# A change to a kernel

A Trainium2 kernel in raw Bass. Each change is traced through the code before it is run; then its result is given, and at the end why.

## The inputs

From the reference program:

~~~python
D_MODEL = 1024
BATCH = 1
SEQ = 1024
DEPTH = 1
DEC_BATCH = 8
DEC_SEQ = 4
PAST_LEN = 8192
PAGE_SIZE = 128
BRANCH_WIDTH = D_MODEL // 2
N_BRANCHES = 3
CONV_A_WIDTH = 31
CONV_A_GROUPS = 8
SGU_CHUNK = 128
SGU_HEADS = 8
CONV_C_WIDTH = 3
N_GROUPS = 4
EXPERTS_PER_GROUP = 8
N_EXPERTS = N_GROUPS * EXPERTS_PER_GROUP
TOP_K = 2
D_FF_EXPERT = D_MODEL // 2
MOE_BLOCK = 128
IN_COLS = 7 * BRANCH_WIDTH + N_BRANCHES * D_MODEL
EPS = 1e-6
kernel_name = "hybrid_conv_sgu_shortconv_hmoe_step"
_drawn_inputs = setup_inputs
def setup_inputs(seed: int = 0) -> dict:
    key = jax.random.key(seed)
    k = jax.random.split(key, 30)
    L, D, W, E, F = DEPTH, D_MODEL, BRANCH_WIDTH, N_EXPERTS, D_FF_EXPERT
    f32 = jnp.float32
    def nrm(i, shape, s):
        return jax.random.normal(k[i], shape, f32) * s
    return {
        "x_prompt": nrm(0, (BATCH, SEQ, D), 1.0),
        "x_sample": nrm(1, (DEC_BATCH, DEC_SEQ, D), 1.0),
        "c_prompt": nrm(2, (BATCH, D), 1.0),
        "c_sample": nrm(3, (DEC_BATCH, D), 1.0),
        "state_conv_a": nrm(4, (L, DEC_BATCH, CONV_A_WIDTH - 1, W), 0.5),
        "state_conv_c": nrm(5, (L, DEC_BATCH, CONV_C_WIDTH - 1, W), 1.0),
        "norm1_g": 1.0 + nrm(6, (L, D), 0.02),
        "norm2_g": 1.0 + nrm(7, (L, D), 0.02),
        "w_ada": nrm(8, (L, D, 6 * D), 0.3 * D ** -0.5),
        "b_ada": nrm(9, (L, 6 * D), 0.02),
        "w_in": nrm(10, (L, D, IN_COLS), D ** -0.5),
        "a_dw_w": nrm(11, (L, CONV_A_WIDTH, W), CONV_A_WIDTH ** -0.5),
        "a_dw_b": nrm(12, (L, W), 0.02),
        "a_norm_g": 1.0 + nrm(13, (L, W), 0.02),
        "a_norm_b": nrm(14, (L, W), 0.02),
        "b_norm_g": 1.0 + nrm(15, (L, W), 0.02),
        "b_norm_b": nrm(16, (L, W), 0.02),
        "b_spatial_w": nrm(17, (L, SGU_HEADS, SGU_CHUNK, SGU_CHUNK), SGU_CHUNK ** -0.5),
        "b_spatial_b": 1.0 + nrm(18, (L, SGU_HEADS, SGU_CHUNK), 0.02),
        "c_conv_w": nrm(19, (L, CONV_C_WIDTH, W), CONV_C_WIDTH ** -0.5),
        "w_branch": nrm(20, (L, N_BRANCHES, W, D), W ** -0.5),
        "w_out": nrm(21, (L, D, D), D ** -0.5),
        "w_router_g": nrm(22, (L, D, N_GROUPS), D ** -0.5),
        "b_router_g": nrm(23, (L, N_GROUPS), 0.01),
        "w_router_e": nrm(24, (L, D, E), D ** -0.5),
        "b_router_e": nrm(25, (L, E), 0.01),
        "w1": nrm(26, (L, E, D, F), D ** -0.5),
        "w3": nrm(27, (L, E, D, F), D ** -0.5),
        "w2": nrm(28, (L, E, F, D), F ** -0.5),
        "final_norm_g": 1.0 + nrm(29, (D,), 0.02),
    }
def setup_inputs(seed=0):
    import zlib
    import numpy as np
    out = dict(_drawn_inputs(seed))
    spreads = {}
    factors = {'norm2_g': 6.913,
     'a_dw_b': 8.0,
     'a_norm_g': 8.0,
     'a_norm_b': 8.0,
     'b_norm_g': 2.907,
     'b_norm_b': 2.8,
     'b_spatial_b': 8.0,
     'b_router_g': 8.0,
     'b_router_e': 8.0,
     'final_norm_g': 2.92}
    for name, (base, spread) in spreads.items():
        noise = np.random.default_rng([zlib.crc32(name.encode()), seed]).standard_normal(out[name].shape)
        drawn = base * np.exp(spread * noise) if base else spread * noise
        out[name] = __import__('jax').numpy.asarray(drawn.astype(out[name].dtype))
    for name, factor in factors.items():
        out[name] = (out[name] * factor).astype(out[name].dtype)
    return out
~~~

## The kernel

This version passes the check below. Parts that the changes do not touch are left out, as marked.

~~~python
import numpy as np
import concourse.bass as bass
from concourse import mybir
from contextlib import ExitStack
F32 = mybir.dt.float32
F32R = mybir.dt.float32r
BF16 = mybir.dt.bfloat16
I32 = mybir.dt.int32
U32 = mybir.dt.uint32
ALU = mybir.AluOpType
ACT = mybir.ActivationFunctionType
AX = mybir.AxisListType
P = 128
D = 1024
KD = D // P
W = D // 2
CW = W // P
SEQ, NS, TS = 1024, 8, 4
SMP = NS * TS
HALF = SEQ // 2
PT = HALF // P
TOK = SEQ + SMP
NT = 2 * PT + 1
KA, KC = 31, 3
HA, HC = KA - 1, KC - 1
HEADS = 8
NE, NG, EG, FF = 32, 4, 8, 512
NR = NG + NE
KF = FF // P
# ... lines 30 to 34 left out
BIG = 3.0e38
TPAD = 2048
NBLK = 9
OOB = 4 * TPAD - 1
# ... lines 39 to 48 left out
NI = O0 + KD
# ... lines 50 to 54 left out
PAR_B, PAR_G, PAR_S, PAR_H = KA + KC, KA + KC + 1, KA + KC + 2, KA + KC + 3
N_PAR = 10
# ... lines 57 to 64 stand in the diff
          b_spatial_b, c_conv_w, w_branch, w_out, w_router_g, b_router_g, w_router_e, b_router_e,
          w1, w3, w2, final_norm_g, y_prompt, y_sample, new_a_prompt, new_c_prompt, new_a_sample,
          new_c_sample, new_v_sample):
    ctx = ExitStack()
    with ctx:
        def sem(name):
            return ctx.enter_context(nc.semaphore(name))
# ... lines 72 to 77 left out
        base = (nc.sbuf_base + 31) // 32 * 32
        top = [base]
        size_of = {F32: 4, F32R: 4, BF16: 2, I32: 4, U32: 4}
        def at(name, shape, dt, offset):
            n = int(np.prod(shape[1:])) * size_of[dt]
            return nc.alloc_sbuf_tensor_at(name, shape, dt, offset=offset), offset + (n + 31) // 32 * 32
        def sb(name, shape, dt=F32):
            t, top[0] = at(name, shape, dt, top[0])
            return t
# ... lines 87 to 100 stand in the diff
        trif = sb("trif", [NE, NE])
# ... lines 102 to 108 left out
        macc_at = top[0]
        macc_lo, _ = at("macc_lo", [P, KD, TM], F32R, macc_at)
        macc = sb("macc", [P, KD, TM])
        act1_at = top[0]
        act1_hi = sb("act1_hi", [P, CW, TM], F32R)
        act1_lo = sb("act1_lo", [P, CW, TM], F32R)
        act1_end = top[0]
# ... lines 116 to 120 left out
        xres, xres_end = at("xres", [P, PT + 1, D], F32, ures_at)
# ... lines 122 to 131 left out
        vT_at = top[0]
# ... lines 133 to 139 left out
        ot_at = top[0]
        ot = [sb(f"ot{s}", [P, TM]) for s in range(2)]
        ot_end = top[0]
# ... lines 143 to 165 left out
        ssq2 = sb("ssq2", [P, NT])
# ... lines 167 to 169 left out
        r2y = sb("r2y", [P, NT])
# ... lines 171 to 190 stand in the diff
        assert o <= act1_at
        ada_u, o = at("ada_u", [P, KD, 512], F32, ures_at)
        assert o <= xres_end
        crow, o = at("crow", [9, D], F32, act1_at)
# ... lines 195 to 224 left out
        gap_at = o
        assert o <= whi_at
        x1a, _ = at("x1a", [P, NT - 1, D], F32, whi_at)
# ... lines 228 to 232 left out
        ohr_at = o
# ... lines 234 to 241 left out
        assert o <= whi_at
# ... lines 243 to 252 stand in the diff
        i8 = sb("i8", [P, NT, 8], U32)
        gif = sb("gif", [P, NT])
        ohg = sb("ohg", [P, NT, NG])
        em = sb("em", [P, NT, NE])
        ef = sb("ef", [P, NT, 2])
        oh = sb("oh", [P, 2, NT, NE])
        ohs = sb("ohs", [P, NT, NE], BF16)
        rk = sb("rk", [P, 2, NT])
        dsti = sb("dsti", [P, 2, NT], I32)
        wk = sb("wk", [P, 2, NT])
        gd = sb("gd", [P, NT, NG])
        gsum = sb("gsum", [P, NT])
        tb0 = sb("tb0", [P, NE], I32)
        tok0 = sb("tok0", [P, NE], I32)
        xcol = sb("xcol", [P, 1], I32)
        xtok = sb("xtok", [P, 1], I32)
        cnt = sb("cnt", [NE, 1])
        need = sb("need", [NE, NBLK - 1])
        posn = sb("posn", [NE, NBLK - 1])
        rowc = sb("rowc", [NE, 1])
# ... lines 273 to 279 stand in the diff
        ft = sb("ft", [P, NT])
        assert top[0] <= nc.sbuf_usable_end, top[0] - nc.sbuf_usable_end
# ... lines 282 to 291 left out
        consts = sem("consts")
# ... lines 293 to 298 left out
        q_ready = [sem(f"q_ready{s}") for s in range(2)]
        q_free = [sem(f"q_free{s}") for s in range(2)]
        z_free = [sem(f"z_free{s}") for s in range(2)]
        whi_ok, wlo_ok = sem("whi_ok"), sem("wlo_ok")
        item_mm = sem("item_mm")
        x_sq, x_n = sem("x_sq"), sem("x_n")
# ... lines 305 to 315 left out
        x1_sq = sem("x1_sq")
# ... lines 317 to 322 stand in the diff
        def zv(s, g):
# ... lines 324 to 326 left out
        def chunk(t, i):
            return t[:, i, :] if isinstance(i, int) else \
                t[:, bass.ds(i, 1), :].rearrange("p o t -> p (o t)")
        def zparts(s, g):
            return [(z[s][:, 0, 0:HALF], 0, HALF)] if g == 0 else \
                [(z[s][:, 0, 0:H2], 0, H2), (z[s][:, 1, 0:HALF - H2], H2, HALF)]
        def zsample(s):
            return z[s][:, 1, HALF - H2:H2]
        def halves(g):
            return [(0, 0, HALF)] if g == 0 else [(0, 0, H2), (1, H2, TM)]
        def seqs(ap):
            return ap.rearrange("p (n t) -> p n t", n=NS)
        def item_no(g, u, s):
            return NI * g + 2 * u + s
# ... lines 341 to 348 left out
        QFILL, QUSE, qn, qf = {}, {}, [0, 0], [0, 0]
        def use(s, *name):
            QFILL[name], QUSE[name] = (s, qn[s]), (s, qf[s])
            qn[s] += 1
            qf[s] += name[0] not in ("ada", "rows")
# ... lines 354 to 361 left out
        for g in range(2):
# ... lines 363 to 371 left out
            for c in range(CW):
                use(c % 2, "mu", g, c)
            use(1, "var", g)
            for c in range(CW):
                use(c % 2, "bc", g, c)
            if g == 0:
                for t in range(PT + 1):
# ... lines 379 to 386 stand in the diff
            if n:
                pe.wait_ge(q_free[s], n + more)
            return s
        def q_wait_ready(eng, *name, more=0):
            s, n = QFILL[name]
            eng.wait_ge(q_ready[s], n + 1 + more)
            return s
        def q_wait_read(eng, *name, more=0):
            s, n = QUSE[name]
            eng.wait_ge(q_free[s], n + 1 + more)
        def ada_buf(j):
            return ada_h[:, j] if j < 2 else ada[:, j % 2] if j < 8 else (ada_u, ada_m)[j % 2][:]
        def before_wait(eng, n):
# ... lines 400 to 402 left out
        def tiles(g):
            return [(t, P) for t in range(PT)] + ([(PT, SMP)] if g else [])
# ... lines 405 to 420 left out
        xs_s = conv_flat[0:SMP, :]
        rt_const, tab_out = sem("rt_const"), sem("tab_out")
# ... lines 423 to 425 left out
        dst_ok, tab_sc = sem("dst_ok"), sem("tab_sc")
# ... lines 427 to 445 left out
        def dense_done(eng):
            eng.wait_ge(item_mm, 2 * NI)
# ... lines 448 to 455 stand in the diff
        def up_no(b, c):
# ... lines 457 to 459 left out
        def chunk_dma(eng, dst, e, kind, c, done):
            if kind == "up":
                src = expert_rows((w1, w3)[c // 2], e, KD)[:, KF * (c % 2):KF * (c % 2) + KF, :]
            else:
                src = expert_rows(w2, e, KF)[:, 2 * c:2 * c + 2, :]
            eng.dma_start(dst[:].rearrange("p (k f) -> p k f", k=src.shape[1]), src).then_inc(done, 16)
# ... lines 466 to 598 left out
        def moe_tensor(pe):
            s = q_wait_free(pe, "rank")
            pe.wait_ge(oh_ok, 1)
            pe.wait_ge(rt_const, N_RT)
# ... lines 603 to 607 left out
            last.then_inc(q_ready[s], 1)
            s = q_wait_free(pe, "cnt")
            for t in range(NT):
                last = pe.matmul(q[s][0:NE, 0, 0:1], ohs[:, t, :], oneb[:, 0:1], start=(t == 0), stop=(t == NT - 1))
            last.then_inc(q_ready[s], 1)
            s = q_wait_free(pe, "tb")
            pe.wait_ge(ohr_ok, 1)
# ... lines 615 to 621 stand in the diff
            pe.wait_ge(row_ok, 1)
            pe.matmul(q[s][0:NE, 0, 0:1], trif[:], rowc[:], start=True, stop=True).then_inc(q_ready[s], 1)
            s = q_wait_free(pe, "list")
            pe.wait_ge(xls_ok, 1)
            pe.matmul(q[s][0:1, 0, 0:MAXX + 1], onef[:, 0:1], xls[:], start=True, stop=True).then_inc(q_ready[s], 1)
            q_wait_read(pe, "tb")
            for s in range(2):
                pe.wait_ge(z_free[s], NI)
# ... lines 630 to 686 left out
        def moe_scalar(act):
# ... lines 688 to 766 left out
            for t in range(NT + 1):
                if t < NT:
                    rows = f_rows[t]
                    act.wait_ge(f_in[t], 32)
                    act.activation(yin[0:rows, t, 0, :], yin[0:rows, t, 0, :], ACT.Copy,
                                   scale=wk[0:rows, 0, t:t + 1]).then_inc(f_a, 1)
                if t:
# ... lines 774 to 777 left out
                    act.activation(xg[t % 2][0:rows, :], yin[0:rows, t - 1, 0, :], ACT.Square,
                                   accum_out=fss[0:rows, t - 1:t]).then_inc(f_sq, 1)
        def moe_vector(dve):
            def tt(out, a, b, op):
                return dve.tensor_tensor(out, a, b, op)
# ... lines 783 to 794 left out
                return last
# ... lines 796 to 804 stand in the diff
            dve.drain()
            for t in range(NT):
                dve.max_index(i8g[:, t, :], m8g[:, t, :], gpad[:, t, :])
            dve.drain()
# ... lines 809 to 821 stand in the diff
            tt(em4, em4, oh4.unsqueeze(2).to_broadcast([P, NT * NG, EG]), ALU.add)
            dve.drain()
            for t in range(NT):
                dve.max(m8[:, t, :], em[:, t, :])
# ... lines 826 to 828 left out
            tt(gif[:], m8[:, :, 0], m8[:, :, 1], ALU.subtract).then_inc(rt_m, 1)
# ... lines 830 to 832 left out
            for k in range(2):
                tt(oh[:, k], io32[:].unsqueeze(1).to_broadcast([P, NT, NE]), ef[:, :, k:k + 1].to_broadcast([P, NT, NE]), ALU.is_equal)
            dve.drain()
            tt(ohs[:], oh[:, 0], oh[:, 1], ALU.add)
            dve.drain()
            for p0 in range(SMP, P, 32):
# ... lines 839 to 845 stand in the diff
            for k in range(2):
                tt(oh[:, k], oh[:, k], rank, ALU.mult)
            dve.drain()
            for k in range(2):
                last = dve.tensor_reduce(rk[:, k, :], oh[:, k], axis=AX.X, op=ALU.add)
# ... lines 851 to 862 stand in the diff
            dve.tensor_scalar(need[:], thr[:], cnt[:, 0:1], None, ALU.is_lt)
# ... lines 864 to 870 stand in the diff
                if n >= NCH:
                    return
                dve.wait_ge(m_hi, n + 1)
                tt(wl[n % RN][:], wr[n % RN][:], whr[n % HN][:].bitcast(F32), ALU.subtract).then_inc(m_lo, 1)
            def rows_low(s):
                tt(xTl[s][:], q[0][:, :, :].rearrange("p b (k t) -> p (b k) t", t=P), xTh[s][:].bitcast(F32),
                   ALU.subtract).then_inc(m_xl, 1)
# ... lines 878 to 1044 left out
        def _(pool):
# ... lines 1046 to 1055 left out
            pool.affine_select(out=ident[:], in_=ident[:], compare_op=ALU.not_equal, fill=1.0, base=0,
                               pattern=[[-1, P]], channel_multiplier=1).then_inc(id_ok, 1)
# ... lines 1058 to 1062 left out
            pool.memset(blk64[:], 0.0).then_inc(consts, 1)
            pool.drain()
            pool.memset(blk2[:], 0.0).then_inc(consts, 1)
            pool.drain()
            pool.wait_ge(consts, 3)
            for h in range(2):
                pool.memset(blk64[64 * h:64 * h + 64, 64 * h:64 * h + 64], 1.0 / 64).then_inc(consts, 1)
                pool.drain()
                pool.memset(blk2[64 * h:64 * h + 64, h:h + 1], 1.0 / 64).then_inc(consts, 1)
                pool.drain()
            pool.memset(p_in[:, 0:HC], 0.0).then_inc(consts, 1)
# ... lines 1074 to 1079 stand in the diff
            def par2(dst, src):
                pool.dma_start(dst, src).then_inc(par2_in, 16)
# ... lines 1082 to 1085 left out
            pool.affine_select(out=wsr[:], in_=wsr[:], compare_op=ALU.is_ge, fill=0.0, base=0,
                               pattern=[[0, HEADS], [-1, P]], channel_multiplier=1).then_inc(wsr_ok, 1)
# ... lines 1088 to 1096 left out
            def bias_load(i):
                j = ORDER[i]
                pool.dma_start(badar[:, i % 2, :], b_ada[0:1, j * 512:(j + 1) * 512].to_broadcast([9, 512])
# ... lines 1100 to 1102 left out
            def mod_store(i):
# ... lines 1104 to 1109 stand in the diff
            pool.drain()
            pool.memset(oneb[:], 1.0).then_inc(rt_const, 1)
            pool.drain()
            pool.memset(trif[:], 1.0).then_inc(rt_const, 1)
            pool.drain()
            pool.memset(onef[:], 1.0).then_inc(rt_const, 1)
            pool.drain()
            pool.wait_ge(rt_const, 5)
            pool.dma_start(table.rearrange("(p n) o -> p (n o)", p=P), tinit[:]).then_inc(tab_out, 16)
            for m, n in ((tri, P), (trif, NE)):
                pool.affine_select(out=m[:], in_=m[:], compare_op=ALU.is_gt, fill=0.0, base=0,
                                   pattern=[[1, n]], channel_multiplier=-1).then_inc(rt_const, 1)
                pool.drain()
            pool.iota(io32[:], pattern=[[1, NE]], base=0, channel_multiplier=0,
                      allow_small_or_imprecise_dtypes=True).then_inc(rt_const, 1)
            pool.drain()
            pool.iota(io16[:], pattern=[[1, MAXX]], base=0, channel_multiplier=0,
                      allow_small_or_imprecise_dtypes=True).then_inc(rt_const, 1)
            pool.drain()
            pool.iota(thr[:], pattern=[[P, NBLK - 1]], base=P, channel_multiplier=0,
                      allow_small_or_imprecise_dtypes=True).then_inc(rt_const, 1)
            pool.drain()
            pool.iota(bval[:], pattern=[[NE, NBLK - 1]], base=NE, channel_multiplier=1,
                      allow_small_or_imprecise_dtypes=True).then_inc(rt_const, 1)
            pool.drain()
# ... lines 1135 to 1141 stand in the diff
            pool.drain()
            pool.wait_ge(aux_ok, 1)
            pool.wait_ge(consts, N_CONST)
# ... lines 1145 to 1151 left out
            def tail_out(g, t, rows, s=0):
                r0 = t * P + g * PT * P
                pool.dma_start(x1_dram[bass.ds(r0, rows), :], chunk(xres, t)[0:rows, :]).then_inc(x1_out, 16)
# ... lines 1155 to 1161 stand in the diff
                    pool.dma_start(new_v_sample[0].rearrange("n t c -> (n t) c"), v_tok[0:SMP, PT, :]).then_inc(v_out, 16)
                    pool.dma_start(new_a_sample[0, :, 0:HA - TS, :], state_conv_a[0, :, TS:HA, :]).then_inc(st_out, 16)
                    q_wait_read(pool, "stA")
                    q_wait_read(pool, "stC")
# ... lines 1166 to 1172 left out
                for t, rows in tiles(g):
                    pool.dma_start(xres[0:rows, t, :], x_rows(g, t)).then_inc(xres_in, 16)
# ... lines 1175 to 1180 left out
                pool.dma_start(B2[:], mod_dram[0:1, 3 * D:4 * D].to_broadcast([P, D])).then_inc(ab_in, 16)
                pool.dma_start(A2[:], mod_dram[0:1, 4 * D:5 * D].to_broadcast([P, D])).then_inc(ab_in, 16)
                if g:
                    pool.wait_ge(alo_ok, 2 * CW)
                    for k, off in enumerate((3, 4)):
                        for n in range(NS):
                            pool.dma_start(xs_s[n * TS:(n + 1) * TS, k * D:(k + 1) * D],
                                           mod_dram[1 + n:2 + n, off * D:(off + 1) * D].to_broadcast([TS, D])
                                           ).then_inc(abs_in, 16)
                q_wait_read(pool, "oT", g, KD - 1)
                if g == 0:
# ... lines 1192 to 1198 stand in the diff
            act.dma_start(crow[0:1, :], c_prompt).then_inc(c_in, 16)
# ... lines 1200 to 1204 left out
            def x_square(g, t):
# ... lines 1206 to 1209 left out
                if n:
                    act.wait_ge(x_sq, n)
                act.activation(x_dump(g)[0:rows], x_stage(g, t)[0:rows, :].rearrange("p (b t) -> p b t", b=2), ACT.Square,
                               accum_out=ssq[0:rows, n:n + 1]).then_inc(x_sq, 1)
# ... lines 1214 to 1242 left out
            def par_read():
                s = q_wait_ready(act, "par")
                act.activation(parT[:], q[s][:, 0, 0:CW * 64].rearrange("p (c n) -> p c n", n=64)[:, :, 0:NPAR],
                               ACT.Copy).then_inc(q_free[s], 1)
            def hist_read():
                s = q_wait_ready(act, "hist")
                for c in range(CW):
                    last = act.activation(
                        a_in[:, c, HA + HALF:].rearrange("p (n t) -> p n t", t=AS)[:, :, 0:HA],
                        q[s][:, c // 2, (c % 2) * 240:(c % 2) * 240 + 240].rearrange("p (n h) -> p n h", h=HA), ACT.Copy)
                last.then_inc(q_free[s], 1)
                q_wait_read(act, "par")
                act.activation(p_hist[:], parT[:, :, PAR_H:NPAR], ACT.Copy)
            def ws_read():
                s = q_wait_ready(act, "ws")
# ... lines 1258 to 1276 stand in the diff
                    act.wait_ge(item_mm, item_no(g, i, 0) + 1)
                    if g or first(i):
                        act.wait_ge(z_free[1], slot_use(g, i))
# ... lines 1280 to 1293 stand in the diff
                    for k in range(3):
                        uk, s = (C0 + 3 * i + k) // 2, (C0 + 3 * i + k) % 2
                        if k == 0:
                            act.wait_ge(item_mm, item_no(g, uk, s) + 1)
                            act.activation(tv(chb, g), zv(s, g), ACT.Copy).then_inc(z_free[s], 1)
# ... lines 1299 to 1301 left out
                        if k == 2:
                            act.wait_ge(z_free[s], slot_use(g, uk) + 1)
                            act.activation(chunk(act0_hi, i)[:, 0:T], cv[:, 0:T], ACT.Copy).then_inc(chi_ok, 1)
# ... lines 1305 to 1379 left out
                def macc_high(i):
                    act.wait_ge(macc_ok, KD * g + i + 1)
                    act.activation(macc_hi[:, i, 0:T], macc[:, i, 0:T], ACT.Copy).then_inc(mhi_ok, 1)
                for i in range(KD):
# ... lines 1384 to 1389 stand in the diff
                    u = j + O0 // 2
                    act.wait_ge(item_mm, item_no(g, u, s) + 1)
                    if j or g:
                        q_wait_ready(act, "oT", g if j else 0, 2 * j - 2 + s if j else KD - 2 + s)
# ... lines 1394 to 1398 left out
                    last.then_inc(ot_ok if g else z_free[s], 1)
# ... lines 1400 to 1402 left out
                for j in range(KD // 2):
                    for s in range(2):
                        if g == 0:
                            if 2 * j + s < PT + 1:
# ... lines 1407 to 1415 stand in the diff
            def tt(out, a, b, op):
                return dve.tensor_tensor(out, a, b, op)
            def rsqrt(y, v, t):
                dve.drain()
                dve.tensor_scalar(y.bitcast(I32), v.bitcast(I32), 1, None, ALU.logical_shift_right)
# ... lines 1421 to 1568 left out
                return last
# ... lines 1570 to 1599 stand in the diff
                dve.drain()
            for g in range(2):
                T = TG[g]
                def a_chunk(i):
# ... lines 1604 to 1607 left out
                    dve.wait_ge(z_free[0], slot_use(g, i) + 1)
                    dve.wait_ge(item_mm, item_no(g, i, 1) + 1)
                    dst = chunk(a_in, i)
# ... lines 1611 to 1885 left out
                out_add(KD // 2 - 1, 1)
# ... lines 1887 to 1899 stand in the diff
            def transposed(out, src):
                n = src.shape[0]
                return pe.transpose(out, src, ident[0:n, 0:n])
            pe.wait_ge(id_ok, 1)
            s = q_wait_free(pe, "sic")
# ... lines 1905 to 1910 left out
            last.then_inc(q_ready[s], 1)
# ... lines 1912 to 1980 left out
            def item(g, i, hi, lo):
                u, s, w, kn = i // 2, i % 2, (NI * g + i) % WS, w_cols(i)
                pe.wait_ge(wlo_ok, NSPLIT * g + i + 1)
                if g or u:
                    pe.wait_ge(z_free[s], slot_use(g, u))
                for b, t0, t1 in halves(g):
                    for k in range(kn):
# ... lines 1988 to 1990 left out
                        pe.matmul(out, w_hi[w][:, k, :], hi[:, k, t0:t1], start=(k == 0), stop=False)
# ... lines 1992 to 2013 stand in the diff
                    item(g, i, macc_hi, macc_lo)
                    return
                w = (NI * g + i) % WS
                pe.wait_ge(wlo_ok, NSPLIT * g + i + 1)
                pe.wait_ge(z_free[s], slot_use(g, i // 2))
# ... lines 2019 to 2026 left out
            def out_transpose(g, j, s):
# ... lines 2028 to 2031 left out
                last.then_inc(q_ready[s], 1)
            for g in range(2):
# ... lines 2034 to 2036 left out
                for i in range(CW):
# ... lines 2038 to 2040 left out
                    if g:
# ... lines 2042 to 2051 stand in the diff
                    item(g, C0 + i, h_hi, h_lo)
                    if g == 0:
                        if i == 0:
                            spatial_weights()
                        elif i == 1:
# ... lines 2057 to 2061 left out
                def v_chunk(i):
# ... lines 2063 to 2068 left out
                    s, n0 = QUSE["vT", g, 0]
# ... lines 2070 to 2161 left out
                if g:
# ... lines 2163 to 2170 stand in the diff
        "b_spatial_w", "b_spatial_b", "c_conv_w", "w_branch", "w_out", "w_router_g", "b_router_g",
# ... lines 2172 to 2187 left out
~~~

## The check

Each version is built for the chip and then run in the instruction-level simulator with its race detector on. The run must end, and the outputs must be finite and agree with the reference within bounds. A version can fail by a data race, a semaphore race, a deadlock, NaN or inf, wrong values, a read of memory that it has not written, or a refusal by the build. The simulator fills memory that was never written with NaN and refuses most reads of bytes that still belong to an earlier tile.

## Change 1, to the kernel above

~~~diff
--- before.py
+++ after.py
@@ -57,8 +57,8 @@
 N_PAR2 = 14
 CG = 4
 ORDER = (0, 2, 1, 3, 4, 5, 6, 7, 8, 9, 10, 11)
-N_RT = 14
-N_CONST = 13
+N_RT = 15
+N_CONST = 14
 COL = dict(a_val=0, a_gt=W, b_u=2 * W, b_v=3 * W, c_b=4 * W, c_c=5 * W, c_h=6 * W, gates=7 * W)
 def build(nc, x_prompt, x_sample, c_prompt, c_sample, state_conv_a, state_conv_c, norm1_g, norm2_g,
           w_ada, b_ada, w_in, a_dw_w, a_dw_b, a_norm_g, a_norm_b, b_norm_g, b_norm_b, b_spatial_w,
@@ -87,14 +87,15 @@
         TG = [HALF, HALF + SMP]
         TM = TG[1]
         ident = sb("ident", [P, P])
-        logit = sb("logit", [P, NT, NR])
+        logit = sb("logit", [P, NT, NE])
+        gpad = sb("gpad", [P, NT, 8])
         tri = sb("tri", [P, P], BF16)
         oneb = sb("oneb", [P, P], BF16)
         io32 = sb("io32", [P, NE])
         vali = sb("vali", [P, 2, NT], I32)
-        valf = sb("valf", [P, 2, NT])
+        vhi = sb("vhi", [P, 2, NT])
+        vlo = sb("vlo", [P, 1])
         io128 = sb("io128", [P, P])
-        tinit = sb("tinit", [P, NBLK * NE], I32)
         thr = sb("thr", [NE, NBLK - 1])
         bval = sb("bval", [NE, NBLK - 1])
         io16 = sb("io16", [NE, MAXX])
@@ -171,20 +172,29 @@
         rw = sb("rw", [P, KD, NR])
         rb = sb("rb", [P, NR])
         assert top[0] <= nc.sbuf_usable_end, top[0] - nc.sbuf_usable_end
-        h2s = [None, None]
+        h2s, h2T, sqd = [None] * (PT + 1), [None] * 2, [None] * 2
         h2s[0], o = at("h2s0", [P, D], F32, act0_at)
-        h2T, o = at("h2T", [P, KD, P], F32, o)
+        h2T[0], o = at("h2T0", [P, KD, P], F32, o)
         A2, o = at("A2", [P, D], F32, o)
         B2, o = at("B2", [P, D], F32, o)
+        for s in range(2):
+            sqd[s], o = at(f"sqd{s}", [P, P], F32, o)
         assert o <= macc_at, o - macc_at
-        junk, o = at("junk", [P, D], F32, act1_at)
-        h2s[1], _ = at("h2s1", [P, D], F32, o)
+        h2T[1], _ = at("h2T1", [P, KD, P], F32, macc_at)
+        o = act1_at
+        for t in range(1, PT + 1):
+            h2s[t], o = at(f"h2s{t}", [P, D], F32, o)
+        assert o <= act1_end
+        junk = h2s[PT]
         ada, o = at("ada", [P, 2, KD, 512], F32, act0_at)
         assert o <= act1_at
         ada_h, o = at("ada_h", [P, 2, KD, 512], F32, h_at)
         assert o <= act0_at
         xTr, o = at("xTr", [P, KD, HALF], F32, whi_at + 3 * KD * P * 4)
         assert o <= conv_at
+        tinit, o = at("tinit", [P, NBLK * NE], I32, ot_at)
+        assert o <= ot_end
+        sp8, o = at("sp8", [P, PT + 1, KD], F32, vT_at)
         xdump, o = at("xdump", [P, D], F32, ot_at)
         assert o <= ot_end
         ada_m, o = at("ada_m", [P, KD, 512], F32, macc_at)
@@ -243,10 +253,9 @@
         g2b, o = at("g2b", [P, 2, D], F32, low_end - 4 * D * 4)
         fgb, o = at("fgb", [P, D], F32, o)
         x1s, o = at("x1s", [P, D], F32, o)
-        ohr, ohr_end = at("ohr", [P, 2, NT, P], F32, ohr_at)
+        ohr, ohr_end = at("ohr", [P, 2, NT, P], BF16, ohr_at)
         assert ohr_end <= top[0]
-        gpad, o = at("gpad", [P, NT, 8], F32, gap_at)
-        m8g, o = at("m8g", [P, NT, 8], F32, o)
+        m8g, o = at("m8g", [P, NT, 8], F32, gap_at)
         i8g, o = at("i8g", [P, NT, 8], U32, o)
         assert o <= whi_at
         m8 = sb("m8", [P, NT, 8])
@@ -273,7 +282,8 @@
         xeq = sb("xeq", [NE, MAXX, NBLK - 1])
         xls = sb("xls", [NE, MAXX + 1])
         xrow = sb("xrow", [1, 3, MAXX + 1], I32)
-        ohv = sb("ohv", [P, 2, NT, NE])
+        ohv = sb("ohv", [P, 2, NT, 2, NE], BF16)
+        tbn = sb("tbn", [P, NE])
         fss = sb("fss", [P, NT])
         fv = sb("fv", [P, NT])
         fy = sb("fy", [P, NT])
@@ -317,6 +327,7 @@
         h2_last = [sem(f"h2_last{s}") for s in range(2)]
         ab_in, abs_in = sem("ab_in"), sem("abs_in")
         h2_ok, h2_out, x1_out = sem("h2_ok"), sem("h2_out"), sem("x1_out")
+        hT_ok, hT_rd, lg_ok = sem("hT_ok"), sem("hT_rd"), sem("lg_ok")
         st_out = sem("st_out")
         block = ctx.enter_context(nc.Block())
         H2 = TM // 2
@@ -379,8 +390,7 @@
                     use(t % 2, "xT", 1, t)
             for n in range(KD):
                 use(n % 2, "oT", g, n)
-        for i in range(PT + 1):
-            use(0, "h2T", 1, i), use(1, "lg", 1, i)
+        use(0, "h2T", 1), use(1, "lg", 1)
         use(0, "rank"), use(1, "cnt"), use(0, "tb"), use(1, "pos"), use(1, "list")
         def q_wait_free(pe, *name, more=0):
             s, n = QUSE[name]
@@ -448,8 +458,8 @@
             eng.wait_ge(h2_last[0], 16 * ((PT + 2) // 2))
             eng.wait_ge(h2_last[1], 16 * ((PT + 1) // 2))
             eng.wait_ge(x1_out, 16 * NT)
-            eng.wait_ge(x1_sq, NT)
-            q_wait_read(eng, "lg", 1, PT)
+            eng.wait_ge(x1_sq, PT + KD * (PT + 1))
+            q_wait_read(eng, "lg", 1)
         def expert_rows(w, e, n):
             rows = w[0, bass.ds(e, 1)] if not isinstance(e, int) else w[0, e:e + 1]
             return rows.rearrange("o (p k) f -> p (o k) f", p=P)
@@ -615,7 +625,7 @@
             for t in range(NT):
                 rows = P if t < NT - 1 else SMP
                 for k in range(2):
-                    last = pe.matmul(q[s][:, 0, 0:NE], ohr[0:rows, k, t, :], ohv[0:rows, k, t, :],
+                    last = pe.matmul(q[s][:, 0, 0:2 * NE], ohr[0:rows, k, t, :], ohv[0:rows, k, t].rearrange("p h e -> p (h e)"),
                                      start=(t + k == 0), stop=(t == NT - 1 and k == 1))
             last.then_inc(q_ready[s], 1)
             s = q_wait_free(pe, "pos")
@@ -796,9 +806,6 @@
             dense_done(dve)
             dve.wait_ge(rt_const, N_RT)
             dve.memset(fss[:], 1.0)
-            dve.memset(gpad[:], -BIG)
-            dve.drain()
-            dve.tensor_copy(gpad[:, :, 0:NG], logit[:, :, 0:NG])
             dve.drain()
             for t in range(NT):
                 dve.max(m8g[:, t, :], gpad[:, t, :])
@@ -809,13 +816,12 @@
             dve.tensor_copy(gif[:], i8g[:, :, 0])
             dve.drain()
             tt(ohg[:], io32[:, 0:NG].unsqueeze(1).to_broadcast([P, NT, NG]), gif[:].unsqueeze(2).to_broadcast([P, NT, NG]), ALU.is_equal)
-            tt(gd[:], logit[:, :, 0:NG], m8g[:, :, 0:1].to_broadcast([P, NT, NG]), ALU.subtract)
+            tt(gd[:], gpad[:, :, 0:NG], m8g[:, :, 0:1].to_broadcast([P, NT, NG]), ALU.subtract)
             dve.drain()
             em4 = em[:, :, :].rearrange("p t (g e) -> p (t g) e", e=EG)
             oh4 = ohg[:, :, :].rearrange("p t g -> p (t g)")
-            for t in range(NT):
-                tt(em[:, t, :].rearrange("p (g e) -> p g e", e=EG), logit[:, t, NG:NR].rearrange("p (g e) -> p g e", e=EG),
-                   ohg[:, t, :].unsqueeze(2).to_broadcast([P, NG, EG]), ALU.mult)
+            tt(em4, logit[:, :, :].rearrange("p t (g e) -> p (t g) e", e=EG),
+               oh4.unsqueeze(2).to_broadcast([P, NT * NG, EG]), ALU.mult)
             dve.drain()
             dve.tensor_scalar(ohg[:], ohg[:], 1.0, BIG, ALU.subtract, ALU.mult)
             dve.drain()
@@ -839,7 +845,8 @@
                 last = dve.memset(ohs[p0:p0 + 32, NT - 1, :], 0.0)
             last.then_inc(oh_ok, 1)
             for k in range(2):
-                tt(ohv[:, k], oh[:, k], valf[:, k, :].unsqueeze(2).to_broadcast([P, NT, NE]), ALU.mult)
+                dve.tensor_scalar(ohv[:, k, :, 0, :], oh[:, k], vlo[:, 0:1], None, ALU.mult)
+                tt(ohv[:, k, :, 1, :], oh[:, k], vhi[:, k, :].unsqueeze(2).to_broadcast([P, NT, NE]), ALU.mult)
             dve.drain()
             s = q_wait_ready(dve, "rank")
             rank = q[s][:, 0, 0:NT * NE].rearrange("p (t e) -> p t e", e=NE)
@@ -851,12 +858,12 @@
             last.then_inc(q_free[s], 1)
             dve.drain()
             for k in range(2):
-                last = dve.scalar_tensor_tensor(dsti[:, k, :], rk[:, k, :], float(NE), ef[:, :, k], ALU.mult, ALU.add)
-            last.then_inc(dst_ok, 1)
-            for k in range(2):
                 last = tt(ohr[:, k], io128[:].unsqueeze(1).to_broadcast([P, NT, P]),
                           rk[:, k, :].unsqueeze(2).to_broadcast([P, NT, P]), ALU.is_equal)
             last.then_inc(ohr_ok, 1)
+            for k in range(2):
+                last = dve.scalar_tensor_tensor(dsti[:, k, :], rk[:, k, :], float(NE), ef[:, :, k], ALU.mult, ALU.add)
+            last.then_inc(dst_ok, 1)
             s = q_wait_ready(dve, "cnt")
             dve.tensor_copy(cnt[:], q[s][0:NE, 0, 0:1]).then_inc(q_free[s], 1)
             dve.drain()
@@ -864,7 +871,11 @@
             dve.drain()
             dve.tensor_reduce(rowc[:], need[:], axis=AX.X, op=ALU.add).then_inc(row_ok, 1)
             s = q_wait_ready(dve, "tb")
-            dve.tensor_scalar(tb0[:], q[s][:, 0, 0:NE], float(OOB), None, ALU.add).then_inc(q_free[s], 1)
+            dve.tensor_copy(tbn[:], q[s][:, 0, 0:NE])
+            dve.drain()
+            dve.scalar_tensor_tensor(tbn[:], q[s][:, 0, NE:2 * NE], float(P), tbn[:], ALU.mult, ALU.add).then_inc(q_free[s], 1)
+            dve.drain()
+            dve.tensor_scalar(tb0[:], tbn[:], -1.0, float(OOB), ALU.mult, ALU.add)
             dve.drain()
             dve.tensor_scalar(tok0[:], tb0[:], TPAD - 1, None, ALU.bitwise_and).then_inc(tok_ok, 1)
             def low(n):
@@ -1074,6 +1085,8 @@
             pool.drain()
             pool.memset(wsS[:], 0.0).then_inc(consts, 1)
             pool.drain()
+            pool.memset(gpad[:], -BIG).then_inc(consts, 1)
+            pool.drain()
             for t_ in (rs_v, ssq2, mv, logit):
                 pool.memset(t_[:], 1.0).then_inc(consts, 1)
                 pool.drain()
@@ -1104,6 +1117,7 @@
                 j = ORDER[i]
                 pool.wait_ge(modr_ok, i - 5)
                 pool.dma_start(mod_dram[:, j * 512:(j + 1) * 512], modr[:, i % 2, :]).then_inc(mod_out[i % 2], 16)
+            pool.wait_ge(x_sq, PT)
             pool.memset(tinit[:], OOB).then_inc(rt_const, 1)
             pool.drain()
             pool.memset(tri[:], 1.0).then_inc(rt_const, 1)
@@ -1135,7 +1149,10 @@
             pool.iota(io128[:], pattern=[[1, P]], base=0, channel_multiplier=0,
                       allow_small_or_imprecise_dtypes=True).then_inc(rt_const, 1)
             pool.drain()
-            pool.iota(valf[:], pattern=[[TPAD, 2], [P, NT]], base=-OOB, channel_multiplier=1,
+            pool.iota(vhi[:], pattern=[[-(TPAD // P), 2], [-1, NT]], base=OOB // P, channel_multiplier=0,
+                      allow_small_or_imprecise_dtypes=True).then_inc(rt_const, 1)
+            pool.drain()
+            pool.iota(vlo[:], pattern=[[0, 1]], base=OOB % P, channel_multiplier=-1,
                       allow_small_or_imprecise_dtypes=True).then_inc(rt_const, 1)
             pool.drain()
             pool.iota(vali[:], pattern=[[TPAD, 2], [P, NT]], base=0, channel_multiplier=1).then_inc(rt_const, 1)
@@ -1155,7 +1172,7 @@
                 n_ = before_wait(pool, PT * g + t + 1)
                 pool.wait_ge(h2_ok, n_)
                 pool.dma_start(h2_dram[bass.ds(r0, rows), :], h2s[s][0:rows, :]
-                               ).then_inc(h2_last[s] if g else h2_out, 16)
+                               ).then_inc(h2_last[t % 2] if g else h2_out, 16)
             for g in range(2):
                 if g == 1:
                     pool.wait_ge(vn_ok, 2 * PT + 1)
@@ -1192,7 +1209,7 @@
                     for t in range(PT):
                         tail_out(0, t, P)
             for t, rows in tiles(1):
-                tail_out(1, t, rows, t % 2)
+                tail_out(1, t, rows, t)
             moe_gpsimd(pool)
         @block.scalar
         def _(act):
@@ -1258,19 +1275,33 @@
                 act.activation(wsT[:], q[s][:, :, :].rearrange("p b (h t) -> p (b h) t", t=P), ACT.Copy).then_inc(q_free[s], 1)
                 q_wait_read(act, "ws")
                 act.drain().then_inc(aux_ok, 1)
-            def tail_squares(g):
-                q_wait_read(act, "oT", g, KD - 1)
-                if g:
-                    q_wait_read(act, "lg", 0, PT - 1)
-                for t, rows in tiles(g):
+            def tail_squares():
+                q_wait_read(act, "oT", 0, KD - 1)
+                for t in range(PT):
                     if t:
-                        act.wait_ge(x1_sq, PT * g + t)
-                    act.activation(junk[0:rows, :], xres[0:rows, t, :], ACT.Square,
-                                   accum_out=ssq2[0:rows, t:t + 1]).then_inc(x1_sq, 1)
-            def tail_tile(g, t, rows=P):
-                s = q_wait_ready(act, "h2T", g, 0, more=t)
-                act.activation(h2T[:, :, 0:rows], q[s][:, :, :].rearrange("p b (k t) -> p (b k) t", t=P)[:, :, 0:rows],
-                               ACT.Copy).then_inc(q_free[s], 1)
+                        act.wait_ge(x1_sq, t)
+                    act.activation(junk[:], xres[:, t, :], ACT.Square, accum_out=ssq2[:, t:t + 1]).then_inc(x1_sq, 1)
+            def chunk_squares(c):
+                q_wait_read(act, "oT", 1, c)
+                for t, rows in tiles(1):
+                    n = c * (PT + 1) + t
+                    if n >= 2:
+                        act.wait_ge(x1_sq, PT + n - 1)
+                    act.activation(sqd[n % 2][0:rows, :], xres[0:rows, t, c * P:(c + 1) * P], ACT.Square,
+                                   accum_out=sp8[0:rows, t, c:c + 1]).then_inc(x1_sq, 1)
+            def tail_tile(t):
+                s = q_wait_ready(act, "h2T", 0, t)
+                act.activation(h2T[0][:], q[s][:, :, :].rearrange("p b (k t) -> p (b k) t", t=P), ACT.Copy).then_inc(q_free[s], 1)
+            def last_tile(t, rows):
+                if t < PT:
+                    act.wait_ge(hT_ok, t + 1)
+                else:
+                    q_wait_ready(act, "h2T", 1)
+                if t >= 2:
+                    act.wait_ge(lg_ok, t - 1)
+                ps = (q[0], z[0])[t % 2]
+                act.activation(h2T[t % 2][:, :, 0:rows], ps[:, :, :].rearrange("p b (k t) -> p (b k) t", t=P)[:, :, 0:rows],
+                               ACT.Copy).then_inc(hT_rd if t < PT else q_free[0], 1)
             for g in range(2):
                 T = TG[g]
                 def a_chunk(i):
@@ -1280,14 +1311,14 @@
                     act.activation(tv(sig, g), zv(0, g), ACT.Sigmoid).then_inc(z_free[0], 1)
                     ahead(g, A0 + 2 * i)
                     if g:
-                        tail_tile(0, i)
+                        tail_tile(i)
                     elif i == 0:
                         par_read()
                     elif i == 1:
                         hist_read()
                     ahead(g, A0 + 2 * i + 1)
                 if g:
-                    tail_squares(0)
+                    tail_squares()
                 for i in range(CW):
                     a_chunk(i)
                 def c_chunk(i):
@@ -1384,6 +1415,8 @@
                     gate(GA0, i)
                     if i:
                         macc_high(i - 1)
+                    if g == 0 and i == 1:
+                        act.wait_ge(tab_out, 16)
                     if g == 0 and 1 <= i < PT + 2:
                         x_square(1, i - 1)
                 def out_item(j, s, ready=None):
@@ -1407,9 +1440,13 @@
                                 h_round(1, 2 * j + s)
                         out_item(j, s)
                         ahead(g, O0 + 2 * j + s)
-            tail_squares(1)
+                        if g and j:
+                            chunk_squares(2 * j - 2 + s)
+                if g:
+                    chunk_squares(KD - 2)
+                    chunk_squares(KD - 1)
             for t, rows in tiles(1):
-                tail_tile(1, t, rows)
+                last_tile(t, rows)
             moe_scalar(act)
         @block.vector
         def _(dve):
@@ -1570,30 +1607,40 @@
             tap_at = {(g, c): 0 for g in range(2) for c in range(CW)}
             def tail_h2(g, t, rows=P, factors=None):
                 scale, shift = factors or (A2, B2)
-                if g == 0:
-                    if t:
-                        dve.wait_ge(h2_out, t * 16)
-                        q_wait_ready(dve, "h2T", g, 0, more=t - 1)
-                elif t < 2:
+                if g == 0 and t:
+                    dve.wait_ge(h2_out, t * 16)
+                    q_wait_ready(dve, "h2T", 0, t - 1)
+                elif g and t == 0:
                     dve.wait_ge(h2_out, PT * 16)
                     q_wait_ready(dve, "h2T", 0, PT - 1)
-                else:
-                    dve.wait_ge(h2_last[t % 2], t // 2 * 16)
-                    q_wait_ready(dve, "h2T", 1, t - 2)
-                h = h2s[t % 2 if g else 0][0:rows, :]
-                y = r2y[0:rows, t:t + 1] if isinstance(t, int) else r2y[0:rows, bass.ds(t, 1)]
-                dve.scalar_tensor_tensor(h, chunk(xres, t)[0:rows, :], y, scale[0:rows, :], ALU.mult, ALU.mult)
+                h = h2s[t if g else 0][0:rows, :]
+                dve.scalar_tensor_tensor(h, xres[0:rows, t, :], r2y[0:rows, t:t + 1], scale[0:rows, :], ALU.mult, ALU.mult)
                 dve.drain()
                 tt(h, h, shift[0:rows, :], ALU.add).then_inc(h2_ok, 1)
             def tail_logits(g, t, rows=P):
                 dve.wait_ge(par2_in, 16 * N_PAR2)
-                s = q_wait_ready(dve, "lg", g, 0, more=t)
-                dst = logit[0:rows, t + PT * g, :] if isinstance(t, int) else \
-                    logit[0:rows, bass.ds(t, 1), :].rearrange("p o r -> p (o r)")
-                tt(dst, q[s][0:rows, 0, 0:NR], rb[0:rows, :], ALU.add).then_inc(q_free[s], 1)
+                if g == 0:
+                    s = q_wait_ready(dve, "lg", 0, t)
+                    src = q[s][0:rows, 0, 0:NR]
+                else:
+                    if t < PT:
+                        dve.wait_ge(lg_ok, t + 1)
+                    else:
+                        q_wait_ready(dve, "lg", 1)
+                    src = q[1][0:rows, t % 2, 64 * (t // 2):64 * (t // 2) + NR]
+                tt(gpad[0:rows, t + PT * g, 0:NG], src[:, 0:NG], rb[0:rows, 0:NG], ALU.add)
+                last = tt(logit[0:rows, t + PT * g, :], src[:, NG:NR], rb[0:rows, NG:NR], ALU.add)
+                if g == 0 or t == PT:
+                    last.then_inc(q_free[1], 1)
             def tail_start(g):
                 nt = PT + g
-                dve.wait_ge(x1_sq, PT + g * (PT + 1))
+                if g:
+                    dve.wait_ge(x1_sq, PT + KD * (PT + 1))
+                    dve.tensor_reduce(ssq2[:, 0:PT], sp8[:, 0:PT, :], axis=AX.X, op=ALU.add)
+                    dve.tensor_reduce(ssq2[0:SMP, PT:PT + 1], sp8[0:SMP, PT:PT + 1, :], axis=AX.X, op=ALU.add)
+                    dve.drain()
+                else:
+                    dve.wait_ge(x1_sq, PT)
                 dve.tensor_scalar(nv[:, 0:nt], ssq2[:, 0:nt], 1.0 / D, EPS, ALU.mult, ALU.add)
                 rsqrt(r2y[:, 0:nt], nv[:, 0:nt], nt_[:, 0:nt])
                 dve.wait_ge(ab_in, 32 * (g + 1))
@@ -1887,13 +1934,10 @@
             tail_start(1)
             for t in range(PT):
                 tail_h2(1, t)
-                if t:
-                    tail_logits(1, t - 1)
             dve.wait_ge(abs_in, 16 * 2 * NS)
-            scale = xs_s[:, D:2 * D]
-            tail_h2(1, PT, SMP, (scale, xs_s[:, 0:D]))
-            tail_logits(1, PT - 1)
-            tail_logits(1, PT, SMP)
+            tail_h2(1, PT, SMP, (xs_s[:, D:2 * D], xs_s[:, 0:D]))
+            for t, rows in tiles(1):
+                tail_logits(1, t, rows)
             moe_vector(dve)
         @block.tensor
         def _(pe):
@@ -1992,22 +2036,42 @@
                         pe.matmul(out, w_hi[w][:, k, :], lo[:, k, t0:t1], start=False, stop=False)
                         last = pe.matmul(out, w_lo[w][:, k, :], hi[:, k, t0:t1], start=False, stop=(k == kn - 1))
                 last.then_inc(item_mm, 1)
-            def h2_transpose(g, t, rows=P):
-                s, n0 = QUSE["h2T", g, 0]
-                pe.wait_ge(q_free[s], n0 + t)
-                pe.wait_ge(h2_ok, t + (PT * g + 1))
+            def h2_transpose(t):
+                s = q_wait_free(pe, "h2T", 0, t)
+                pe.wait_ge(h2_ok, t + 1)
                 for k in range(KD):
-                    last = transposed(q[s][:, k // 4, (k % 4) * P:(k % 4) * P + rows],
-                                      h2s[t % 2 if g else 0][0:rows, k * P:(k + 1) * P])
+                    last = transposed(q[s][:, k // 4, (k % 4) * P:(k % 4 + 1) * P], h2s[0][:, k * P:(k + 1) * P])
                 last.then_inc(q_ready[s], 1)
-            def logits(g, t, rows=P):
+            def logits(t):
                 pe.wait_ge(par2_in, 16 * N_PAR2)
-                q_wait_read(pe, "h2T", g, 0, more=t)
-                s, n0 = QUSE["lg", g, 0]
-                pe.wait_ge(q_free[s], n0 + t)
+                q_wait_read(pe, "h2T", 0, t)
+                s = q_wait_free(pe, "lg", 0, t)
                 for k in range(KD):
-                    last = pe.matmul(q[s][0:rows, 0, 0:NR], h2T[:, k, 0:rows], rw[:, k, :], start=(k == 0), stop=(k == KD - 1))
+                    last = pe.matmul(q[s][:, 0, 0:NR], h2T[0][:, k, :], rw[:, k, :], start=(k == 0), stop=(k == KD - 1))
                 last.then_inc(q_ready[s], 1)
+            def last_transpose(t, rows):
+                if t == 0:
+                    q_wait_free(pe, "h2T", 1)
+                elif t == 1:
+                    pe.wait_ge(z_free[0], NI)
+                else:
+                    pe.wait_ge(hT_rd, t - 1)
+                pe.wait_ge(h2_ok, PT + t + 1)
+                ps = (q[0], z[0])[t % 2]
+                for k in range(KD):
+                    last = transposed(ps[:, k // 4, (k % 4) * P:(k % 4) * P + rows], h2s[t][0:rows, k * P:(k + 1) * P])
+                last.then_inc(hT_ok if t < PT else q_ready[0], 1)
+            def last_logits(t, rows):
+                if t == 0:
+                    q_wait_free(pe, "lg", 1)
+                if t < PT:
+                    pe.wait_ge(hT_rd, t + 1)
+                else:
+                    q_wait_read(pe, "h2T", 1)
+                for k in range(KD):
+                    last = pe.matmul(q[1][0:rows, t % 2, 64 * (t // 2):64 * (t // 2) + NR], h2T[t % 2][:, k, 0:rows],
+                                     rw[:, k, :], start=(k == 0), stop=(k == KD - 1))
+                last.then_inc(lg_ok if t < PT else q_ready[1], 1)
             def out_item(g, j, s):
                 i = O0 + 2 * j + s
                 if i > O0:
@@ -2042,10 +2106,10 @@
                         if i == 0:
                             out_transpose(0, KD // 2 - 1, 0)
                             out_transpose(0, KD // 2 - 1, 1)
-                        h2_transpose(0, i)
+                        h2_transpose(i)
                     item(g, A0 + 2 * i + 1, h_hi, h_lo)
                     if g:
-                        logits(0, i)
+                        logits(i)
                     else:
                         ada_mm(4 + i)
                 for i in range(3 * CW):
@@ -2163,8 +2227,10 @@
                     out_transpose(g, KD // 2 - 1, 0)
                     out_transpose(g, KD // 2 - 1, 1)
             for t, rows in tiles(1):
-                h2_transpose(1, t, rows)
-                logits(1, t, rows)
+                last_transpose(t, rows)
+                if t:
+                    last_logits(t - 1, P)
+            last_logits(PT, SMP)
             moe_tensor(pe)
 _INS = ["x_prompt", "x_sample", "c_prompt", "c_sample", "state_conv_a", "state_conv_c", "norm1_g", "norm2_g",
         "w_ada", "b_ada", "w_in", "a_dw_w", "a_dw_b", "a_norm_g", "a_norm_b", "b_norm_g", "b_norm_b",
~~~

### Trace

1. Hunks in order.
- `N_RT` goes 14→15 and `N_CONST` 13→14.
- `logit` shrinks to 32 columns. `gpad` becomes permanent. `valf` is replaced by `vhi` and `vlo`. `tinit` moves to `ot_at`.
- `h2s` becomes five buffers, `h2T` two, `sqd` two. `h2T[1]` sits at `macc_at`, `h2s[1..4]` in act1, `junk` is `h2s[4]`, `sp8` is at `vT_at`.
- `ohr` and `ohv` become BF16, and `tbn` is new.
- Semaphores `hT_ok`, `hT_rd`, `lg_ok` are new. There is one `use` each for `h2T` and `lg` in g=1.
- `x1_sq` ends at PT+KD*(PT+1). The table matmul is 64 columns wide.
- DVE group routing reads `gpad`. `dsti` is computed after `ohr`. `tb0` is formed from two halves.
- Pool waits `x_sq`, and ACT waits `tab_out`.
- Squares are taken per column chunk. The last tiles pipeline over `q[0]`, `z[0]` and `q[1]`.

2. Do the constant counts agree? For `rt_const`: five memsets, two selects, io32, io16, thr, bval, io128 make 12; `vhi`, `vlo` and `vali` make 15. `consts` gains exactly the `gpad` memset. Both agree.

3. Space. NT=9. `logit` goes 1312→1152 bytes padded, `gpad` adds 288, `vlo` 32, `tbn` 128, and `tinit` gives back 1152. `ohv` stays at 2304. The permanent total falls. Act1 holds 2*4*544*4=17408 bytes, and four 4096-byte h2s take 16384. Act0 overlays total 4*4096+2*512=17408, guarded by an assert; its base is in left-out lines, but two act-sized halves give exactly that size.

4. Table encoding. The low part is 127-p and the high part is 63-16k-t. Then low+128*high = 8191-(p+128t+2048k). `tb0` = 8191 minus that, which is the token code. An empty slot gives 8191 = OOB, as before. Values up to 127 and 63 are exact in bf16, and the products accumulate in fp32. `tbn` is copied, drained, then combined, and `q_free` comes from the last PSUM read. This is right.

5. Padding rows 32..127 of tile 8: `gpad` is -BIG in all eight columns. The maximum is -BIG, the difference is 0, and `logit` is 1.0. Everything stays finite, and `ohs` is zeroed there.

6. `tinit` shares bytes with `xdump`. Pool waits `x_sq >= 4`, so the first four squares are done before the memset. The DMA then raises `tab_out`, and ACT waits for 16 before `x_square(1, 0)`. `ot` is written by ACT later still. Could this deadlock? The `mod_store` calls are not printed before the memset, and the first four squares do not need the table. No cycle appears.

7. `x1_sq`: g=0 gives 4. Chunk n=5c+t; n=2 waits 5, so n=0 is finished with `sqd[0]`; n=39 waits 42, so n=37 is finished. The end is 44, which both `tail_start(1)` and `dense_done` await. Chunks run 0..5 inside the loop for j=1..3, then 6 and 7. Each waits for the `oT` read of its own chunk. `out_item` has already signalled `ot_ok` before each chunk wait, so the printed lines show no circular wait.

8. `junk` now covers act1 bytes 12288..16384. ACT writes it after the final oT of g=0 is read, before its own g=1 high parts. Low parts come by subtraction from the high parts. That closes from the printed lines. `sp8` takes 160 bytes at `vT_at`; its other users are in left-out lines, and no conflict is shown.

9. Transposes. Tile 0 → `q[0]`, tile 1 → `z[0]` after `z_free[0] >= NI`. Tile 2 → `q[0]` after `hT_rd >= 1`, tile 3 → `z[0]` after `hT_rd >= 2`, tile 4 → `q[0]` after `hT_rd >= 3`. ACT writes `h2T[0]` for tile 2 after `lg_ok >= 1`, and tile 4 after `lg_ok >= 3`. Each producer has one increment per tile, and the last ones use `q_ready`/`q_free`. No semaphore ambiguity is found.

10. `h2s` and its DMAs: tile t has its own buffer, and `tail_h2(1, 0)` still waits `h2_out` at 64. `h2_last` reaches 48 and 32, equal to the `dense_done` amounts. Closed.

11. Logits banks. `last_logits` writes `q[1][0:rows, t % 2, 64 * (t // 2):...]`: tile 0 bank 0 columns 0..35, tile 1 bank 1, tile 2 bank 0 columns 64..99, tile 3 bank 1, tile 4 bank 0 columns 128..163. Only tile 0 has `q_wait_free(pe, "lg", 1)`. DVE reads tile 0 after `lg_ok >= 1`, through two adds on bank 0, all 128 partitions.

12. Does something hold PE's tile 2 writes until DVE has read tile 0? PE before tile 2 logits waits `hT_rd >= 3` (from ACT) and, in `last_transpose(3)`, `h2_ok >= 8` (from DVE). DVE issues all five `tail_h2` before its first `tail_logits`, so `h2_ok` at any value up to 9 precedes the read of tile 0. `q_free[1]` rises only at t == PT. Nothing orders DVE's bank 0 read against PE's bank 0 writes of tile 2 or tile 4.

13. Are disjoint columns a defence? The Trainium skill's PSUM page says two engines on one bank and quadrant collide whatever the columns, reads included, and that guarding must be by bank and quadrant. Alternating banks separates neighbours t and t+1, not t and t+2. DVE finishes the short tile 4 h2 around when PE can be issuing tile 2's eight matmuls, so overlap in time is possible. Elsewhere `ot_ok` hands a z slot from one engine to the other, and `z_free` waits do the same.

14. Does the start flag spoil tile 0's data? It clears bits only and the earlier group is complete, so values survive; the issue is only the conflict.

15. Weighing: arithmetic, counts, space and slot reuse hold. The one open place is `q[1]` bank 0, written by PE for tiles 2 and 4 while DVE reads tile 0 or 2, with no ordering edge. The forecast is a PSUM bank race there; the remaining doubt is whether the check asks for actual overlap in time, which the schedule might miss.

Verdict before the run: it fails with a data race (chance of passing: 45 in 100).

### Result

The version failed with a data race.

~~~text
PsumBankConflict: PSUM bank conflict (core 0): PE WRITE(q1) and the earlier DVE READ(q1) both use PSUM bank 6, partitions 0-31, and nothing orders them: the earlier instruction is DVE instruction #1212 and engine PE is only synchronized with DVE instructions through #1208.
Prior Instruction I-6033 : DVE TensorTensor out=[dt.float32@logit_50_set+128:[[288, 128], [1, 32]]] in=[dt.float32@q1_set+4:[[1024, 128], [1, 32]], dt.float32@rb_130_set+4:[[36, 128], [1, 32]]] op=AluOpType.add 
Current Instruction I-13492 :  PE Matmult wait:S[hT_rd]>=3 out=[dt.float32@q1_set+64:[[1024, 128], [1, 36]]] in=[dt.float32@rw_129_set:[[288, 128], [1, 36]], dt.float32@h2T0_132_set:[[1024, 128], [1, 128]]] start_tensor_calc=True stop_tensor_calc=False tile_size=(128, 128) tile_position=(0, 0) 
~~~

## Trying a fix

Step 12: `hT_rd>=3` admits PE's tile 2 write at `q1_set+64`, while DVE #1212, tile 0's `logit` add, lies beyond #1208. Waiting for `q_ready` of `"lg", 1` before every DVE read orders all five writes first, covering bank 1 too.

~~~diff
--- before.py
+++ after.py
@@ -1624,8 +1624,5 @@
                     src = q[s][0:rows, 0, 0:NR]
                 else:
-                    if t < PT:
-                        dve.wait_ge(lg_ok, t + 1)
-                    else:
-                        q_wait_ready(dve, "lg", 1)
+                    q_wait_ready(dve, "lg", 1)
                     src = q[1][0:rows, t % 2, 64 * (t // 2):64 * (t // 2) + NR]
                 tt(gpad[0:rows, t + PT * g, 0:NG], src[:, 0:NG], rb[0:rows, 0:NG], ALU.add)
~~~

PE's last logits matmul raises `q_ready[1]` after all writes to both banks. PE never needs a DVE logits read before that, and all five `tail_h2` calls come earlier, so no cycle forms. The tiles keep disjoint columns, and a later start clears bits but keeps data. No count or space changes. The remaining doubt is a second fault, likely in the chunked squares or the overlays whose other users are left out. Chance of passing: 77 in 100.

The patched version passed the check.

The run confirms the order at `q[1]`; no chip ran the patched version. It cures the fault but adds more order than the banks need: tile 1's read in bank 1 now waits for tile 4's write in bank 0. All overlap of g=1 logits reads with logits matmuls is given up. The forecast's "PE never needs a DVE logits read" holds for g=1 reads only: PE does wait for DVE's g=0 logits reads, for instance in `q_wait_free(pe, "lg", 1)`. Those reads come before the g=1 tail, so no cycle follows.

## Why change 1 failed

The deciding rule, in the Trainium skill's PSUM page and in the message, is that engines must be ordered per bank and quadrant, whatever the columns. The passing kernel made PE wait `q_free[s]` at `n0 + t` for every tile. In the g=1 tail change 1 keeps such a wait for tile 0 only, so nothing orders DVE's read of tile 0 before PE's write of tile 2 in the same bank.

On a chip, overlap in time would raise `PSUM_COLLISION` and can return wrong read data; how often is not run.

The trace in hindsight. Steps 11 to 13 decided it: the bank map, the missing edge and the bank rule.

Step 15 is false in "The one open place is `q[1]` bank 0". Bank 1 was equally open: PE writes tile 3 there after `h2_ok` >= 9 and `hT_rd` >= 4, and neither follows DVE's read of tile 1. The patched version orders both banks with the one wait on `q_ready[1]`.

Step 13's "DVE finishes the short tile 4 h2 around when PE can be issuing" is a timing guess, and its `ot_ok` remark rested on left-out lines, as did step 8's `sp8` and step 6's `mod_store`. Step 8's "That closes from the printed lines" is also too strong: the lines that write `act1_lo`, whose bytes `junk` covers, are left out.

The doubt whether overlap in time is needed is settled: the checker objects to the missing order.

To carry over. When a change replaces a per-tile wait on a PSUM slot by fresh columns in alternating banks, list for each reused bank the other engine's accesses and find what orders each of them before or after the new write. Disjoint columns do not separate two engines in one bank and quadrant.
